# A change to a kernel

A Trainium2 kernel in raw Bass. Each change is traced through the code before it is run; then its result is given, and at the end why.

## The inputs

From the reference program:

~~~python
D_MODEL = 1024
BATCH = 1
SEQ = 256
DEPTH = 2
LRU_WIDTH = D_MODEL // 2
LRU_HEADS = 8
LRU_HEAD_DIM = LRU_WIDTH // LRU_HEADS
CONV_WIDTH = 4
LRU_C = 8.0
RWKV_WIDTH = D_MODEL // 2
RWKV_HEAD_DIM = 64
RWKV_HEADS = RWKV_WIDTH // RWKV_HEAD_DIM
DECAY_LORA = 64
AAA_LORA = 64
GATE_LORA = 128
RWKV_IN = 3 * RWKV_WIDTH + DECAY_LORA + AAA_LORA + GATE_LORA
EVEN_IN = 2 * LRU_WIDTH + RWKV_IN
GN_EPS = 64e-5
DIFF_HEAD_DIM = 64
DIFF_HEADS = D_MODEL // (2 * DIFF_HEAD_DIM)
DIFF_V_DIM = 2 * DIFF_HEAD_DIM
QKV_DIM = 2 * DIFF_HEADS * 2 * DIFF_HEAD_DIM + DIFF_HEADS * DIFF_V_DIM
ROPE_DIM = DIFF_HEAD_DIM // 4
ROPE_THETA = 500000.0
Q_BLOCK = 128
FFN_DIM = 2816
N_EXPERTS = 8
TOP_K = 2
EXPERT_DIM = 3584
RMS_EPS = 1e-6
F32 = jnp.float32
GRID_W = 64
CTX_LEN = 256
QBLK = 128
ROPE_THETA_2 = 10000.0
EPS = 1e-6
POOL_GROUPS = 4
POOL_CH = 64
POOL_DIM = POOL_GROUPS * POOL_CH
POOL_WINDOWS = (2, 4, 8, 16)
HEAD_DIM = 64
GQA_HEADS = 12
GQA_KV_HEADS = 4
MLA_HEADS = 8
MLA_V = 64
def setup_inputs(seed=0):
    out = dict(first_inputs(seed))
    for name, value in second_inputs(seed + 1).items():
        if name != "x":
            out[name + "_2"] = value
    return out
def setup_inputs(seed=0):
    import zlib
    import numpy as np
    out = dict(_drawn_inputs(seed))
    spreads = {}
    factors = {'e_gate_a_b': 8.0,
     'e_gate_x_b': 8.0,
     'e_k_k': 4.963,
     'e_k_a': 2.825,
     'e_gn_w': 3.714,
     'e_gn_b': 3.824,
     'o_k_norm': 3.162,
     'o_lambda_q1': 2.693,
     'o_subln': 3.998,
     'ctx_2': 3.295,
     'l0_ada_b_2': 4.057,
     'l0_norm_mix_2': 5.975,
     'l0_norm_ffn_2': 2.684,
     'l0_pool_scale_2': 5.824,
     'l0_q_gain_2': 8.0,
     'l0_k_gain_2': 8.0,
     'l1_ada_b_2': 4.533,
     'l1_norm_mix_2': 8.0,
     'l1_norm_ffn_2': 2.964,
     'l1_mla_q_a_gain_2': 8.0,
     'l1_mla_kv_a_gain_2': 8.0,
     'l1_mla_w_uq_2': 4.619,
     'l1_mla_q_gain_2': 8.0,
     'l1_mla_k_gain_2': 8.0,
     'l1_na_q_gain_2': 8.0,
     'l1_na_k_gain_2': 8.0,
     'l1_na_rpb_2': 40.765}
    for name, (base, spread) in spreads.items():
        noise = np.random.default_rng([zlib.crc32(name.encode()), seed]).standard_normal(out[name].shape)
        drawn = base * np.exp(spread * noise) if base else spread * noise
        out[name] = jnp.asarray(drawn.astype(out[name].dtype))
    for name, factor in factors.items():
        out[name] = (out[name] * factor).astype(out[name].dtype)
    return out
~~~

## The kernel

This version passes the check below. Parts that the changes do not touch are left out, as marked.

~~~python
import math
import numpy as np
import concourse.bass as bass
from concourse import mybir
from contextlib import ExitStack
P = 128
D = 1024
KD = D // P
T = 256
NT = T // P
F_FFN = 2816
N_EXP = 8
F_EXP = 3584
RING = 4
SLOT = 3 * D
FBLK = 128
NB_FFN = F_FFN // FBLK
# ... lines 18 to 26 left out
COLS = 384
# ... lines 28 to 37 left out
FIRST = {}
# ... lines 39 to 77 left out
def program(nc, x_in, ctx_in, pos_in, pack_in, const_in, band_in, bias_in, stream_in, out):
# ... lines 79 to 85 left out
    MUL, ADD, SUB, MAX, MIN = ALU.mult, ALU.add, ALU.subtract, ALU.max, ALU.min
    ctx = ExitStack()
    with ctx:
        def sb(name, cols, dt=f32):
            return ctx.enter_context(nc.sbuf_tensor(name, [P, cols], dt))
# ... lines 91 to 97 left out
        small = sb("small", 768)
        ARENA = (nc.sbuf_usable_end - 16512) // 4 - (RING * SLOT + 2 * NT * D + N_PACK + N_CONST + 192 + 64 + 768) - 40
        with nc.sbuf_tensor("arena", [P, ARENA], f32) as arena:
# ... lines 101 to 106 stand in the diff
        psum = ctx.enter_context(nc.psum_tensor("psum", [P, 8, 512], f32))
        sems = {}
        def sem(name):
            if name not in sems:
                sems[name] = ctx.enter_context(nc.semaphore(name))
            return sems[name]
# ... lines 113 to 120 left out
        def parts(o, n, spec, **kw):
            base, tile = (0, r_low) if o < LOW else (LOW, r_mid) if o < PARTS0 else (PARTS0, r_high)
            v = tile[:, o - base:o - base + n]
            return v.rearrange(spec, **kw)
        def vec(name, i=0, n=1):
            o = PACK[name][0] + i
            return pack[:, o:o + n]
# ... lines 128 to 135 left out
        x_tm = x[:, :].rearrange("p (j d) -> p j d", j=NT)
# ... lines 137 to 162 left out
        ss, ctx_rstd = sm("ss", 4), sm("ctx_rstd", 2)
        scT = sm("scT", 16)
# ... lines 165 to 175 left out
        def squares_act(act):
            act.activation(eps_root, eps_col, ACT.Sqrt)
            for j in range(NT):
# ... lines 179 to 181 left out
                act.activation(xn[:, j, :], x_tm[:, j, :], ACT.Square, accum_out=ss[:, j:j + 1]).then_inc(sem("x_squares"), 1)
# ... lines 183 to 229 left out
        def rows_lo_dve(dve, src, gain, hi, lo, hi_name, hi0, lo_name, filler, rstd_ctx=None):
            rstd = tokens_root_dve(dve, NT if rstd_ctx is None else 2 * NT)
            dve.tensor_scalar(rows_tm[:, 0, :], src[:, 0, :], rstd[:, 0:1], None, MUL)
            step(dve, dve.tensor_scalar(rows_tm[:, 1, :], src[:, 1, :], rstd[:, 1:2], None, MUL), "norm_xn")
            if rstd_ctx is not None:
                step(dve, dve.tensor_copy(rstd_ctx, rstd[:, NT:2 * NT]), "dve_step")
            filler()
            for half in range(2):
                dve.wait_ge(sem(hi_name), hi0 + half + 1)
                for c in range(4 * half, 4 * half + 4):
                    ins = dve.scalar_tensor_tensor(lo[:, c, :], chunk_ps(c), gain(c), hi[:, c, :].bitcast(f32), MUL, SUB)
                if half or lo_name == "px_lo":
                    ins.then_inc(sem(lo_name), 1)
            dve.sem_inc(sem("norm_half"), 1)
            dve.sem_inc(sem("norm_hT"), 1)
# ... lines 245 to 249 left out
        def idle_pe(pe, n, bank=7):
# ... lines 251 to 260 left out
        O_SPLIT = 11264
        w_hi, w_lo = [parts(O_SPLIT + i * 4 * D, 4 * D, "p (b n) -> p b n", b=2) for i in range(2)]
# ... lines 263 to 274 stand in the diff
            return (nb - 4) // RING, 2 + (nb - 4) // RING * RING
        def gate_up_pe(pe, f, at, i):
# ... lines 277 to 293 stand in the diff
            pe.wait_ge(sem(s + "_h"), blk + 1)
            pe.wait_ge(f["used"][r], turn + 1)
            for j in range(tiles):
                for hf in range(2):
                    dst = psum[:, f["bank"] - 2 * tiles + 2 * j + hf, :]
                    hi, lo = [d[:, i % 4, hf * 512:(hf + 1) * 512] for d in (d_hi, d_lo)]
                    h_hi, h_lo = f["h_hi"][:, b, j * P:(j + 1) * P], f["h_lo"][:, b, j * P:(j + 1) * P]
                    pe.matmul(dst, h_hi, hi, start=first, stop=False)
                    pe.matmul(dst, h_hi, lo, start=False, stop=False)
                    ins = pe.matmul(dst, h_lo, hi, start=False, stop=last)
# ... lines 304 to 306 left out
        def blocks_pe(pe, f, ph, t0, b0, nb, spread):
            def gu(i, it=0):
                gate_up_pe(pe, f, place(ph, t0, b0, i, it), i)
            def dn(i, it=0):
                down_pe(pe, f, place(ph, t0, b0, i, it), i, i == 0, i == nb - 1, i == nb - 1)
            loops, tail = turns(nb)
            gu(0)
            gu(1)
            dn(0)
            with pe.Fori(0, loops) as it:
                for u in range(RING):
                    gu(2 + u, it)
                    dn(1 + u, it)
            for i in range(tail, nb):
                gu(i)
                dn(i - 1)
                if spread and i == tail + 1:
                    spread()
            dn(nb - 1)
        def split_act(act, f, at, i):
            r, turn, blk = at
            act.wait_ge(f["ready"][r], turn * 16 + 16)
            for part in range(2):
                act.activation(w_hi[:, i % 2, part * D:part * D + D], slot_of[r][:, part * D:part * D + D], ACT.Copy)\
                   .then_inc(sem(f["name"] + "_w_hi"), 1)
            if i >= 4 or f.get("ahead"):
                act.wait_ge(sem(f["name"] + "_dn"), blk - 3 + f.get("ahead", 0))
            act.activation(d_hi[:, i % 4, :], slot_of[r][:, 2 * D:3 * D], ACT.Copy).then_inc(sem(f["name"] + "_w_hi"), 1)
# ... lines 335 to 344 stand in the diff
            def stage(i, it=0):
                silu_act(act, f, at(i, it), i)
# ... lines 347 to 356 left out
        def split_dve(dve, f, at, i, first=0, end=3):
            r, turn, blk = at
            for part in range(first, end):
                o = part * D
                hi, lo = [w[:, i % 2, o:o + D] if part < 2 else d[:, i % 4, :] for w, d in ((w_hi, d_hi), (w_lo, d_lo))]
                dve.wait_ge(sem(f["name"] + "_w_hi"), blk * 3 + (part + 1))
                ins = dve.tensor_tensor(lo, slot_of[r][:, o:o + D], hi.bitcast(f32), SUB)
                if part == 1:
                    ins.then_inc(sem(f["name"] + "_w_lo"), 1)
                elif part == 2:
                    ins.then_inc(f["used"][r], 1)
# ... lines 368 to 379 stand in the diff
                return place(ph, t0, b0, i, it)
            def stage(i, it=0):
# ... lines 382 to 390 left out
            for i in range(tail, nb):
                stage(i)
                if spread and i - tail in (0, 1):
                    spread(i - tail)
        swiglu = blocks("ffn", T, 4, O_W, w_ready, w_used, x_hi, x_lo)
        def ffn_at(name, q, i):
            return place(FIRST[name] % RING, FIRST[name] // RING, q * NB_FFN, i, 0)
        def ffn_pe(pe, q, name, spread=None):
            n0 = FIRST[name]
            pe.wait_ge(sem("x_lo"), q + 1)
            blocks_pe(pe, swiglu, n0 % RING, n0 // RING, q * NB_FFN, NB_FFN, spread)
        def ffn_act(act, k, q, name, gain=None):
            n0 = FIRST[name]
            split_act(act, swiglu, ffn_at(name, q, 0), 0)
            if gain:
                rows_hi_act(act, k, gain, x_hi, "x_hi")
            else:
                act.wait_ge(sem("norm_tr"), 4 * k + 4)
                ffn_x_hi_act(act, swiglu, 0, k + 1)
            split_act(act, swiglu, ffn_at(name, q, 1), 1)
            blocks_act(act, swiglu, n0 % RING, n0 // RING, q * NB_FFN, NB_FFN)
        def first_split_dve(dve, name, q):
            split_dve(dve, swiglu, ffn_at(name, q, 0), 0, 0, 2)
        def ffn_norm_dve(dve, k, q, name, src, gain, shift):
            norm_dve(dve, k, src, gain, shift, 0, lambda: first_split_dve(dve, name, q), rooted=True)
        def ffn_x_hi_act(act, f, cond, ready=None):
            for half in range(2):
# ... lines 418 to 420 left out
                act.activation(f["x_hi"][:, ks, :], hT[:, ks, T * cond:T * cond + T], ACT.Copy).then_inc(sem("x_hi"), 1)
        def ffn_x_lo_dve(dve, f, q, cond):
            for half in range(2):
                ks = slice(4 * half, 4 * half + 4)
                dve.wait_ge(sem("x_hi"), 2 * q + half + 1)
                ins = dve.tensor_tensor(f["x_lo"][:, ks, :], hT[:, ks, T * cond:T * cond + T],
                                        f["x_hi"][:, ks, :].bitcast(f32), SUB)
            ins.then_inc(sem("x_lo"), 1)
        def ffn_dve(dve, q, name, spread=None, meanwhile=None):
            n0 = FIRST[name]
            split_dve(dve, swiglu, ffn_at(name, q, 0), 0, 2, 3)
            split_dve(dve, swiglu, ffn_at(name, q, 1), 1)
            if meanwhile:
                meanwhile()
            blocks_dve(dve, swiglu, n0 % RING, n0 // RING, q * NB_FFN, NB_FFN, spread)
        def add_tokens(dve, q, dst, scale_row=None, tmp=None, name="rms_in"):
            for j in range(NT):
                for hf in range(2):
                    if 2 * j + hf < 2 * NT - 1:
                        out_tile_dve(dve)
                    else:
                        dve.wait_ge(sem("ffn_dn"), (q + 1) * NB_FFN)
                    add_half_dve(dve, dst, j, hf, 0, scale_row, tmp, name if hf or name != "rms_in" else "dve_step")
        def out_tile_pe(pe, n0, lhs, j, first, last):
# ... lines 445 to 458 left out
        def out_proj_pe(pe, n0, lhs, tiles):
            for t, j in enumerate(tiles):
                out_tile_pe(pe, n0, lambda k: lhs[:, k, :], j, t == 0, t + 1 == len(tiles))
# ... lines 462 to 475 left out
        def add_tile_dve(dve, dst, j, src, scale_row=None, tmp=None):
# ... lines 477 to 480 left out
        def out_x_dve(dve, n0, scale_row=None, tmp=None, bank=0, halves=True):
            for j in range(NT):
                for hf in range(2):
                    if hf == 0 and (halves or j + 1 < NT):
                        out_tile_dve(dve)
                    elif j + 1 == NT:
                        slot_used(dve, n0 + 2)
                    add_half_dve(dve, x_tm, j, hf, bank, scale_row, tmp, "rms_in" if hf else "dve_step")
        ADA_0 = [0, 1, 4, 6, 10, 11, ADA_SLOTS - ADA_LATE, ADA_SLOTS]
        ADA_SPLIT = ADA_0[3]
        COND_AT = 32 - 2
        cond_z = [ar(o, KD * 62, "p (k n) -> p k n", k=KD) for o in (29200, 25600)]
# ... lines 493 to 499 stand in the diff
            step(dve, dve.tensor_copy(z[:, :, COND_AT:COND_AT + 2], scT.rearrange("p (k n) -> p k n", k=KD)), "ada_z")
        def ada_slot(l, s):
# ... lines 502 to 530 left out
        def ada_mods_dve(dve, l):
            dve.wait_ge(sem("ada_tr"), l + 1)
            b = vec(f"l{l}_ada_b_2", 0, 48).unsqueeze(2).to_broadcast([P, 48, 2])
# ... lines 534 to 538 left out
            for which in range(2):
                g = vec(f"l{l}_norm_{('mix', 'ffn')[which]}_2", 0, 8)
# ... lines 541 to 655 left out
        def lru_dve(dve):
# ... lines 657 to 659 left out
            for c in range(4):
                S(dve.tensor_scalar(u1[:, c, :], pj[:, c, 1:257], vec("e_conv_w", c), vec("e_conv_b", c), MUL, ADD))
            for n in range(1, 4):
                for c in range(4):
                    S(dve.scalar_tensor_tensor(u1[:, c, :], pj[:, c, 1 + n:257 + n], vec("e_conv_w", 4 * n + c),
# ... lines 665 to 686 left out
        def lru_pe(pe):
            pe.wait_ge(sem("lru_dve"), 2)
            for q, name in enumerate(("gate_a", "gate_x")):
# ... lines 690 to 698 stand in the diff
                                         bias=vec(b, c))
            ins.then_inc(sem("lru_act"), 1)
            act.wait_ge(sem("lru_dve"), 3)
            act.activation(u4, u2, ACT.Exp)
# ... lines 703 to 707 left out
        def shift_dve(dve, c0, c1, name):
            for c in range(c0, c1):
                step(dve, dve.scalar_tensor_tensor(ps[:, c, :], pj[:, 8 + c, 3:259], vec("e_shift_mu", c), ps[:, c, :],
# ... lines 711 to 718 left out
        def rwkv_in_dve(dve):
# ... lines 720 to 728 left out
            for c in range(4):
                S(dve.scalar_tensor_tensor(t5[:, c, :], k[:, c, :], vec("e_k_k", c),
# ... lines 731 to 736 left out
            S(dve.tensor_tensor(t2, t4, t2, SUB), "rw_dve")
            dve.wait_ge(sem("rw_act"), RW_A)
            S(dve.tensor_tensor(t1, t1, k, MUL))
            for c in range(4):
                S(dve.scalar_tensor_tensor(nrm[:, c, :], r[:, c, :], vec("e_r_k", c), t1[:, c, :], MUL, MUL),
# ... lines 742 to 754 left out
        def rwkv_keys_act(act):
            act.wait_ge(sem("rw_dve"), RW_K)
            for c in range(4):
                ins = act.activation(nrm[:, c, :], ps[:, 4 + c, :], ACT.Square, scale=vec("e_k_k", c))
# ... lines 759 to 762 left out
               .then_inc(sem("rw_act"), 1)
        def rwkv_in_act(act):
# ... lines 765 to 771 stand in the diff
                                         bias=vec(b, c))
                if q == 0:
# ... lines 774 to 780 stand in the diff
            act.activation(gg, psum[:, 4:6, :].rearrange("p b (c t) -> p (b c) t", c=2), ACT.Copy)\
               .then_inc(sem("rw_act"), 1)
            act.wait_ge(sem("rw_dve"), RW_CUM)
            act.activation(t2, t2, ACT.Exp)
            step(act, act.activation(t6, t4, ACT.Exp), "act_step")
            act.activation(t4, t4, ACT.Exp, scale=-1.0).then_inc(sem("rw_act"), 1)
# ... lines 787 to 795 left out
        def rwkv_in_pe(pe):
# ... lines 797 to 801 left out
            for c in range(4):
                at = (c % 2) * T
                pe.matmul(psum[:, c // 2, at:at + T], w2a2[0:64, c * P:(c + 1) * P], arena[0:64, 0:256],
# ... lines 805 to 817 stand in the diff
            head_sum_pe(pe)
            ada_pe(pe, 0, ADA_0[2], ADA_0[3])
# ... lines 820 to 1046 left out
        def rwkv_out_pe(pe):
# ... lines 1048 to 1052 left out
            n0 = FIRST["e_out"]
            def part(k, j):
# ... lines 1055 to 1099 left out
        def split_proj(tag, name, widths, tiles, n, hi, lo, x, piece0, done, turn=0, mm0=0):
# ... lines 1101 to 1107 left out
        def piece_act(act, f, i):
            src, hi, lo = piece(f, i)
# ... lines 1110 to 1117 left out
        def piece_dve(dve, f, i):
            src, hi, lo = piece(f, i)
            dve.wait_ge(sem("piece_hi"), f["piece0"] + i + 1)
            dve.tensor_tensor(lo, src, hi.bitcast(f32), SUB).then_inc(sem("piece_lo"), 1)
# ... lines 1122 to 1143 left out
        def split_proj_pe(pe, f):
            for s, w in enumerate(f["widths"]):
                if s >= 2:
                    pe.wait_ge(sem(f["tag"] + "_ev"), s - 1)
                for half in range(2):
# ... lines 1149 to 1153 left out
                    for j in range(f["tiles"][s]):
                        dst = psum[:, 4 * ((s + f["turn"]) % 2) + j, 0:w]
                        for k in range(KD // 2):
                            hi, lo = f["hi"][:, b, k * w:(k + 1) * w], f["lo"][:, b, k * w:(k + 1) * w]
# ... lines 1158 to 1161 left out
                    ins.then_inc(w_used[(f["n0"] + s) % RING] if half else sem("piece_mm"), 1)
# ... lines 1163 to 1228 left out
        def diff_cols_act(act):
# ... lines 1230 to 1232 left out
            act.activation(lam2, lam2, ACT.Exp).then_inc(sem("df_sin"), 1)
        def diff_dve(dve):
# ... lines 1235 to 1239 left out
            for s in range(N_QKV):
                for i in next_pieces(qkv_split, s):
                    piece_dve(dve, qkv_split, i)
                if s in (2, 3, 5, 6):
                    part, j = s // 4, (s + 1) % 3 % 2
# ... lines 1245 to 1332 left out
        def diff_pe(pe):
            split_proj_pe(pe, qkv_split)
            for part in range(2):
                pe.wait_ge(sem("df_rope"), part + 1)
                pe.wait_ge(sem("qkv_ev"), N_QKV - 1 + part)
# ... lines 1338 to 1396 left out
        gts = sm("gts", 4)
# ... lines 1398 to 1410 left out
        before = ar(8960, P)
# ... lines 1412 to 1463 left out
        def moe_gate_up_pe(pe, at):
            r, turn, pair = at
            for k in range(KD):
                if k == 0:
                    pe.wait_ge(sem("moe_w_lo"), 3 * pair + 2)
                elif k == 4:
                    pe.wait_ge(sem("moe_w_lo"), 3 * pair + 3)
                hi, lo = [steps_of(w[:, 0, :], k) for w in (wp_hi, wp_lo)]
# ... lines 1472 to 1477 left out
        def moe_transpose_pe(pe, at, p, chunks=(), ctx_parts=()):
# ... lines 1479 to 1493 left out
        def moe_down_pe(pe, at, p):
            r, turn, pair = at
            pe.wait_ge(sem("moe_h"), pair + 1)
            pe.wait_ge(e_used[r + 1], turn + 1)
            for h in range(2):
                for hf in range(2):
                    dst = psum[:, 4 + hf, :]
                    hi, lo = [d[:, 2 * (p % 2) + h, hf * 512:(hf + 1) * 512] for d in (d_hi, d_lo)]
# ... lines 1502 to 1573 left out
        def moe_split_act(act, at, p, first=0, end=6, free=True):
            r, turn, pair = at
            for q in range(first, end):
# ... lines 1577 to 1581 left out
                if q < 4:
                    if free:
                        act.wait_ge(sem("moe_gu"), 4 * pair + (q - 3))
                    dst = steps_of(wp_hi[:, 0, :], 2 * q, 2)
                else:
                    act.wait_ge(sem("moe_dn"), 2 * pair + (q - 7 + AHEAD))
                    dst = d_hi[:, 2 * (p % 2) + q - 4, :]
                act.activation(dst, src, ACT.Copy).then_inc(sem("moe_w_hi"), 1)
        def moe_stage_act(act, at, nxt, p, chunks=(), ctx_parts=(), out=None, xe_next=False):
# ... lines 1591 to 1593 left out
            act.activation(e_silu.rearrange("p (b n) -> p b n", b=2), gate_up[:, :, 0, :], ACT.Silu).then_inc(sem("moe_silu"), 1)
# ... lines 1595 to 1602 left out
            for src, k in zip(spare, chunks):
                act.activation(xe[:, k, :], src, ACT.Copy, scale=vec("o_ln_ffn", k))
# ... lines 1605 to 1616 left out
        def moe_act(act):
            for c in range(KD):
# ... lines 1619 to 1622 left out
                ins = act.activation(hT[:, c, 0:T], chunk_ps(c), ACT.Copy, scale=vec("o_ln_ffn", c))
            ins.then_inc(sem("norm_act"), 1)
            for j in range(NT):
                act.activation(rows_hi(j), xn[:, j, :].rearrange("p (k e) -> p k e", k=KD), ACT.Copy)\
# ... lines 1627 to 1633 stand in the diff
            moe_split_act(act, moe_at(0, 0), 0, 3, 6, False)
            moe_stage_act(act, moe_at(0, 0), moe_at(0, 1), 0)
            def visit(v, more):
# ... lines 1637 to 1649 left out
        def visit_col(v, j):
            return bass.ds(v * NT + j, 1) if not isinstance(v, int) else slice(v * NT + j, v * NT + j + 1)
# ... lines 1652 to 1658 left out
        def moe_xe_dve(dve, v):
            dve.wait_ge(sem("moe_gather"), 2 * v + 1)
            gain = vec("o_ln_ffn", 0, 4).unsqueeze(2).to_broadcast([P, 4, CAP])
# ... lines 1662 to 1666 left out
            dve.tensor_tensor(xe_lo, xe, xe_hi.bitcast(f32), SUB).then_inc(sem("moe_xe"), 1)
        def moe_split_dve(dve, at, p, first=0, end=6):
            r, turn, pair = at
            for q in range(first, end):
                src = piece_of(r, q)
                hi, lo = [steps_of(w[:, 0, :], 2 * q, 2) if q < 4 else d[:, 2 * (p % 2) + q - 4, :]
                          for w, d in ((wp_hi, d_hi), (wp_lo, d_lo))]
                dve.wait_ge(sem("moe_w_hi"), 6 * pair + (q + 1))
                ins = dve.tensor_tensor(lo, src, hi.bitcast(f32), SUB)
# ... lines 1676 to 1679 left out
        def moe_stage_dve(dve, at, nxt, p, out=None, xe_next=None):
# ... lines 1681 to 1685 left out
            if xe_next is not None:
                dve.wait_ge(sem("moe_xe_hi"), xe_next + 2)
                dve.tensor_tensor(xe_lo, xe, xe_hi.bitcast(f32), SUB).then_inc(sem("moe_xe"), 1)
# ... lines 1689 to 1707 left out
        def moe_rows_lo_dve(dve, j):
            dve.wait_ge(sem("moe_rows_hi"), j + 1)
            hi = rows_hi(j).bitcast(f32)
            step(dve, dve.tensor_tensor(xn_lo[:, j, :].rearrange("p (k e) -> p k e", k=KD),
                                        xn[:, j, :].rearrange("p (k e) -> p k e", k=KD), hi, SUB), "dve_step")
        def moe_plan_dve(dve):
# ... lines 1714 to 1732 left out
            for j in range(NT):
                S(dve.tensor_tensor(gts[:, 2 + j:3 + j], top[:, 8 * j + 1:8 * j + 2], top[:, 8 * j:8 * j + 1], SUB),
# ... lines 1735 to 1747 left out
            moe_split_dve(dve, moe_at(0, 0), 0, 2, 3)
        def moe_weights_dve(dve):
# ... lines 1750 to 1756 stand in the diff
            for j in range(NT):
                S(dve.tensor_scalar(oneh, iota8, topf[:, 2 * j + 1:2 * j + 2], gts[:, j:j + 1], ALU.is_equal, MUL))
                S(dve.tensor_scalar(wgt[:, :, j], iota8, topf[:, 2 * j:2 * j + 1], gts[:, 2 + j:3 + j],
# ... lines 1760 to 1764 left out
        def moe_more_visits_dve(dve):
# ... lines 1766 to 1769 left out
            S(dve.tensor_tensor(rank, rank, over, SUB))
# ... lines 1771 to 1833 left out
        def spread_out_dve(dve, q, dst, bank=6):
            dve.wait_ge(sem("spread_ps"), q + 1)
            step(dve, dve.tensor_copy(dst, psum[:, bank:bank + 2, :].rearrange("p b n -> p (b n)")), "spread_ev")
        def spread_dve(dve, q, layer, idx, cond, dst, diag, bank=6):
            spread_diag_dve(dve, layer, idx, cond, diag)
            spread_out_dve(dve, q, dst, bank)
        def spread_pe(pe, q, diag, bank=6):
            pe.wait_ge(sem("spread_diag"), q + 1)
            for b in range(2):
                ins = pe.matmul(psum[:, bank + b, :], cst("ones"), diag[:, 512 * b:512 * b + 512], start=True, stop=True)
            ins.then_inc(sem("spread_ps"), 1)
# ... lines 1845 to 1974 left out
        def l0_piece_act(act, i):
            src, hi, lo = l0_piece(i)
# ... lines 1977 to 1981 left out
        def l0_piece_dve(dve, i):
            src, hi, lo = l0_piece(i)
            dve.wait_ge(sem("piece_hi"), L0_PIECE0 + i + 1)
            dve.tensor_tensor(lo, src, hi.bitcast(f32), SUB).then_inc(sem("piece_lo"), 1)
        def l0_lo_dve(dve, cond, ks, turn):
            dve.wait_ge(sem("l0_x_hi"), turn)
            hi, lo = l0_x[cond]
# ... lines 1989 to 2010 left out
        def l0_unit_pe(pe, u):
# ... lines 2012 to 2016 left out
            for half in range(2):
                i = 2 * q + half
                pe.wait_ge(sem("piece_lo"), L0_PIECE0 + i + 1)
                for j in range(NT):
                    dst = psum[:, l0_bank(q, cond) + j, 0:COLS]
                    tk = slice(j * P, (j + 1) * P)
                    for k in range(KD // 2):
                        kk = half * (KD // 2) + k
                        hi, lo = [t[:, i % 4, k * COLS:(k + 1) * COLS] for t in (l0_hi, l0_lo)]
# ... lines 2026 to 2153 left out
        def l0_dve(dve):
# ... lines 2155 to 2173 left out
            for m in range(2):
                for c in range(2):
                    S(dve.tensor_scalar(mixT[c][:, m * T:m * T + T], psum[:, 3 + m, c * T:c * T + T],
                                        vec("l0_pool_scale_2", c), None, MUL), "pool_yev" if m * c else "dve_step")
# ... lines 2178 to 2183 left out
            def add_x(j):
                add_tile_dve(dve, x_tm, j, psum[:, 2 * j:2 * j + 2, :].rearrange("p b n -> p (b n)"), gB[0], gtmp)
            def ahead():
                split_dve(dve, swiglu, ffn_at("l0_ffn", 1, 0), 0)
# ... lines 2188 to 2192 left out
            norm_dve(dve, 5, xc_tm, lambda c: ge(0, 1, 1, c), lambda c: mod[0][:, 24 + c, 1:2], T, ahead, True, bank=4)
            ffn_x_lo_dve(dve, pair[0], 1, 1)
            split_dve(dve, swiglu, ffn_at("l0_ffn", 1, 1), 1)
# ... lines 2196 to 2199 left out
        def axial_dve(dve, v, groups, width, name, j, half, scratch):
# ... lines 2201 to 2203 left out
            cos, sin = [tab[:, f, :, :].unsqueeze(1).to_broadcast([P, groups, 2, half]) for f in range(2)]
            tmp = [scratch[:, 2 * i * n:2 * (i + 1) * n].rearrange("p (g a d) -> p g a d", g=groups, a=2) for i in range(2)]
            rope_dve(dve, w[:, :, :, 0, :], w[:, :, :, 1, :], cos, sin, tmp, None)
        fB, fdiag, ftmp = ar(8192, 1024), ar(9216, 1024), ar(10240, 1024)
        def gated_ffn_pe(pe, g, q, name):
            ffn_pe(pe, q, name, lambda: spread_pe(pe, g, fdiag))
        def gated_ffn_dve(dve, g, k, q, layer, cond, dst, name):
            ffn_norm_dve(dve, k, q, name, dst, lambda c: ge(layer, 1, cond, c),
                         lambda c: mod[layer][:, 24 + c, cond:cond + 1])
            ffn_x_lo_dve(dve, swiglu, q, 0)
            def spread(turn):
                if turn:
                    spread_out_dve(dve, g, fB)
                else:
                    spread_diag_dve(dve, layer, 5, cond, fdiag)
# ... lines 2219 to 2225 stand in the diff
        ctx_fm = ar(27648, 2048, "p (k t) -> p k t", k=KD)
        def pair_at(i):
            n0 = FIRST["l0_ffn"]
            return place(n0 % RING, n0 // RING, NB_FFN, i, 0)
# ... lines 2230 to 2236 left out
        def pair_pe(pe):
            pe.wait_ge(sem("x_lo"), 2)
            for i in range(N_PAIR):
                half = i // NB_FFN
                if i == NB_FFN:
                    pe.wait_ge(sem("x_lo"), 3)
                gate_up_pe(pe, pair[half], pair_at(i), i)
# ... lines 2244 to 2252 left out
                if i == NB_FFN + 1:
                    pe.wait_ge(sem("pair_sum"), 1)
                if i:
                    b = (i - 1) % NB_FFN
                    down_pe(pe, pair[0], pair_at(i - 1), i - 1, b == 0, b == NB_FFN - 1)
                if i in (2, NB_FFN + 2):
                    if half:
                        pe.wait_ge(sem("pair_ev"), KD)
                    spread_pe(pe, 2 + half, fdiag)
            down_pe(pe, pair[1], pair_at(N_PAIR - 1), N_PAIR - 1, False, True)
        def pair_act(act):
            split_act(act, swiglu, pair_at(0), 0)
# ... lines 2265 to 2269 left out
            for i in range(N_PAIR):
# ... lines 2271 to 2286 left out
                if i == CTX_TURN + KD:
                    act.wait_ge(sem("pair_ev"), 2 * KD)
                    act.activation(x_hi, ctx_fm, ACT.Copy).then_inc(sem("px_hi"), 1)
# ... lines 2290 to 2303 left out
        def pair_dve(dve):
            for i in range(N_PAIR):
                half = i // NB_FFN
                hidden_dve(dve, swiglu, pair_at(i), i)
                if i == NB_FFN:
                    dve.wait_ge(sem("ffn_dn"), 2 * NB_FFN)
# ... lines 2310 to 2321 left out
                if i == CTX_TURN + KD:
                    dve.wait_ge(sem("px_hi"), 3)
                    dve.tensor_tensor(x_lo, ctx_fm, x_hi.bitcast(f32), SUB).then_inc(sem("px_lo"), 1)
# ... lines 2325 to 2333 left out
        l1_hi, l1_lo = [[parts(o, 2 * HALF, "p (b n) -> p b n", b=2) for o in at] for at in ((14976, 21120), (18048, 24192))]
        l1_x = ((low[:, :, T:2 * T], low[:, :, 0:T]), (x_hi, x_lo))
# ... lines 2336 to 2371 left out
        def l1_piece_act(act, i):
            src, hi, lo = l1_piece(i)
# ... lines 2374 to 2380 stand in the diff
            elif i == 10:
                act.wait_ge(sem("piece_mm"), N_QKV + 1)
# ... lines 2383 to 2385 left out
        def l1_piece_dve(dve, i):
            src, hi, lo = l1_piece(i)
            dve.wait_ge(sem("piece_hi"), L1_PIECE0 + i + 1)
            dve.tensor_tensor(lo, src, hi.bitcast(f32), SUB).then_inc(sem("piece_lo"), 1)
        def l1_unit_pe(pe, u):
# ... lines 2391 to 2393 left out
            for half in range(2):
                i = i0 + half
                pe.wait_ge(sem("piece_lo"), L1_PIECE0 + i + 1)
                src, hi, lo = l1_piece(i)
                for j in range(NT):
                    dst = psum[:, bank + j, 0:w]
                    tk = slice(j * P, (j + 1) * P)
                    for k in range(KD // 2):
# ... lines 2402 to 2404 left out
                        pe.matmul(dst, xh[:, kk, tk], lo[:, kw], start=False, stop=False)
# ... lines 2406 to 2610 left out
        def l1_dve(dve):
# ... lines 2612 to 2627 left out
            dve.wait_ge(sem("ffn_dn"), 3 * NB_FFN)
# ... lines 2629 to 2684 left out
        def _(sp):
# ... lines 2686 to 2727 left out
            with sp.Fori(N_EXP - 1, n_visits) as v:
                expert = sp.value_load(plan_i[0:1, bass.ds(v + 1, 1)], min_val=0, max_val=N_EXP - 1)
# ... lines 2730 to 2738 left out
            n0 = FIRST["l1_in"]
            g0 = n0 // RING + 1
# ... lines 2741 to 2744 left out
            for n in [*range(g0 * RING, n0 + 4), n0 + 6, n0 + 7, n0 + 4, n0 + 5, *range(n0 + 8, (g0 + 2) * RING)]:
# ... lines 2746 to 2756 left out
        def _(pe):
# ... lines 2758 to 2767 left out
            rwkv_out_pe(pe)
            ada_pe(pe, 0, ADA_0[6], ADA_0[7])
            norm_pe(pe, 1, rows_tm)
            ada_tr_pe(pe, 0)
            idle_pe(pe, 6)
            ffn_pe(pe, 0, "e_ffn")
            idle_pe(pe, 4)
            norm_pe(pe, 2, rows_tm)
            idle_pe(pe, 4)
            diff_pe(pe)
            idle_pe(pe, 3, 5)
# ... lines 2779 to 2788 left out
        def _(act):
# ... lines 2790 to 2792 left out
            act.activation(lexp, lz, ACT.Exp, scale=-1.0).then_inc(sem("lru_act"), 1)
# ... lines 2794 to 2805 left out
            ffn_act(act, 1, 0, "e_ffn", lambda c: vec("e_ln_ffn", c))
# ... lines 2807 to 2817 left out
            ffn_act(act, 7, 3, "l1_ffn")
        @block.vector
# ... lines 2820 to 2826 stand in the diff
            lru_dve(dve)
            ctx_squares_dve(dve)
            rwkv_keys_dve(dve)
            rwkv_in_dve(dve)
            rwkv_dve(dve)
            rwkv_out_dve(dve)
            def ahead():
                ada_rows_dve(dve)
                first_split_dve(dve, "e_ffn", 0)
            rows_lo_dve(dve, x_tm, lambda c: vec("e_ln_ffn", c), x_hi, x_lo, "x_hi", 0, "x_lo", ahead, ctx_rstd)
            ffn_dve(dve, 0, "e_ffn", None, lambda: ada_mods_dve(dve, 0))
            add_tokens(dve, 0, x_tm)
            rows_lo_dve(dve, x_tm, lambda c: vec("o_ln_mix", c), x_hi, x_lo, "px_hi", 0, "px_lo",
                        lambda: first_pieces_dve(dve, qkv_split, 0, 1))
            dve.wait_ge(sem("ctx_in"), 32)
            diff_dve(dve)
            norm_dve(dve, 3, x_tm, lambda c: vec("o_ln_ffn", c), None, 0, None, rooted=True, shared=True)
            moe_dve(dve)
            norm_dve(dve, 4, x_tm, lambda c: ge(0, 0, 0, c), lambda c: mod[0][:, c, 0:1], 0,
# ... lines 2846 to 2849 left out
            gated_ffn_dve(dve, 5, 7, 3, 1, 0, x_tm, "l1_ffn")
def constants():
# ... lines 2852 to 2873 left out
    for g, w in enumerate((2, 4, 8, 16)):
        lo, hi = np.clip(tok - w // 2, 0, T), np.clip(tok - w // 2 + w, 0, T)
        src = np.arange(T)[:, None]
        band[g] = ((src >= lo) & (src < hi)) / (hi - lo).astype(np.float32) - (src == tok)
# ... lines 2878 to 2905 left out
def stream(i):
    w = np.zeros((N_STREAM, P, SLOT), np.float32)
    def columns(n0, m, widths, nk):
        at = 0
# ... lines 2910 to 2912 left out
    def rows(n0, m):
        for s in range(3):
            part = m[3 * s * P:min(3 * s + 3, KD) * P]
# ... lines 2916 to 2982 left out
~~~

## The check

Each version is built for the chip and then run in the instruction-level simulator with its race detector on. The run must end, and the outputs must be finite and agree with the reference within bounds. A version can fail by a data race, a semaphore race, a deadlock, NaN or inf, wrong values, a read of memory that it has not written, or a refusal by the build. The simulator fills memory that was never written with NaN and refuses most reads of bytes that still belong to an earlier tile. The race detector takes semaphore waits and drains, with what follows from them, as order. Queue order serves between TensorE's matmuls and transposes, except in the row-tile case below; on another engine it does not order a compute instruction's write after an earlier compute instruction's read, whatever the distance. It also counts as data races, when nothing orders them, two engines on one PSUM bank and 32-partition quadrant, reads included; two matmuls from different row tiles of one tiling mode into one bank and quadrant; and two Pool instructions in which different Q7 cores both read or both write the same 16 partitions, the cores being counted from each operand's start partition. A wait on an engine's compute instruction covers its earlier compute instructions. Most reads of SBUF or PSUM bytes last written under another tensor's name are refused, padding included.

## Change 1, to the kernel above

~~~diff
--- before.py
+++ after.py
@@ -101,6 +101,9 @@
             pass
         PARTS0 = 10240
         LOW = 6144
+        R_ALL = 29696
+        with nc.sbuf_tensor("r_all", [P, R_ALL], f32r) as r_all:
+            pass
         r_low = sb("r_low", LOW, f32r)
         r_mid = sb("r_mid", PARTS0 - LOW, f32r)
         r_high = sb("r_high", 29696 - PARTS0, f32r)
@@ -263,12 +266,14 @@
         d_hi, d_lo = [parts(O_SPLIT + (8 + 4 * i) * D, 4 * D, "p (b n) -> p b n", b=4)
                       for i in range(2)]
         x_hi, x_lo = [parts(o, 2048, "p (k t) -> p k t", k=KD) for o in (0, 27648)]
+        def x_parts(k):
+            return bass.AP(tensor=r_all, offset=T * k, ap=[[R_ALL, P], [27648, 2], [1, T]])
         def blocks(name, n, bank, o, ready, used, hi, lo):
             def pair(at):
                 return ar(at, 2 * n, "p (b t) -> p b t", b=2)
             h_hi, h_lo = [parts(PARTS0 + 2 * n * i, 2 * n, "p (b t) -> p b t", b=2) for i in range(2)]
             return {"name": name, "n": n, "bank": bank, "ready": ready, "used": used, "x_hi": hi, "x_lo": lo,
-                    "silu": pair(o), "h": pair(o + 2 * n), "h_hi": h_hi, "h_lo": h_lo}
+                    "x_both": x_parts, "silu": pair(o), "sums": pair(o + 2 * n), "h_hi": h_hi, "h_lo": h_lo}
         def place(ph, t0, b0, i, it):
             return (ph + i) % RING, it + (t0 + (ph + i) // RING), it * RING + (b0 + i)
         def turns(nb):
@@ -277,17 +282,16 @@
             r, turn, blk = at
             s, n, b = f["name"], f["n"], i % 2
             pe.wait_ge(sem(s + "_w_lo"), blk + 1)
-            if i >= 2:
-                pe.wait_ge(sem(s + "_h"), blk - 1)
+            if i >= 1:
+                pe.wait_ge(sem(s + "_sum"), 2 * blk)
             for part in range(2):
                 for k in range(KD):
                     o = part * D + k * P
-                    dst = psum[:, f["bank"] + b, part * n:part * n + n]
+                    dst = psum[:, f["bank"] + part, 0:2 * n]
                     hi, lo = w_hi[:, b, o:o + P], w_lo[:, b, o:o + P]
-                    pe.matmul(dst, hi, f["x_hi"][:, k, :], start=(k == 0), stop=False)
-                    pe.matmul(dst, hi, f["x_lo"][:, k, :], start=False, stop=False)
-                    ins = pe.matmul(dst, lo, f["x_hi"][:, k, :], start=False, stop=(k == KD - 1))
-            ins.then_inc(sem(s + "_gu"), 1)
+                    pe.matmul(dst, hi, f["x_both"](k), start=(k == 0), stop=False)
+                    ins = pe.matmul(dst[:, n:2 * n], lo, f["x_hi"][:, k, :], start=False, stop=(k == KD - 1))
+                ins.then_inc(sem(s + "_gu"), 1)
         def down_pe(pe, f, at, i, first, last, marks=False):
             r, turn, blk = at
             s, b, tiles = f["name"], i % 2, f["n"] // P
@@ -335,10 +339,14 @@
         def silu_act(act, f, at, i):
             r, turn, blk = at
             s, b = f["name"], i % 2
-            act.wait_ge(sem(s + "_gu"), blk + 1)
-            if i >= 2:
-                act.wait_ge(sem(s + "_h"), blk - 1)
-            act.activation(f["silu"][:, b, :], psum[:, f["bank"] + b, 0:f["n"]], ACT.Silu).then_inc(sem(s + "_silu"), 1)
+            if i >= 1:
+                act.wait_ge(sem(s + "_h"), blk)
+            for part in range(2):
+                act.wait_ge(sem(s + "_gu"), 2 * blk + (part + 1))
+                act.activation(f["sums"][:, part, :], psum[:, f["bank"] + part, 0:f["n"]], ACT.Copy)\
+                   .then_inc(sem(s + "_half"), 1)
+            act.wait_ge(sem(s + "_sum"), 2 * blk + 1)
+            act.activation(f["silu"][:, b, :], f["sums"][:, 0, :], ACT.Silu).then_inc(sem(s + "_silu"), 1)
         def blocks_act(act, f, ph, t0, b0, nb):
             def at(i, it=0):
                 return place(ph, t0, b0, i, it)
@@ -368,12 +376,17 @@
         def hidden_dve(dve, f, at, i):
             r, turn, blk = at
             s, n, b = f["name"], f["n"], i % 2
+            for part in range(2):
+                dve.wait_ge(sem(s + "_half"), 2 * blk + (part + 1))
+                dve.tensor_tensor(f["sums"][:, part, :], f["sums"][:, part, :], psum[:, f["bank"] + part, n:2 * n], ADD)\
+                   .then_inc(sem(s + "_sum"), 1)
+            up = f["sums"][:, 1, :]
             dve.wait_ge(sem(s + "_silu"), blk + 1)
-            up = psum[:, f["bank"] + b, n:2 * n]
-            dve.tensor_tensor(f["h"][:, b, :], f["silu"][:, b, :], up, MUL)
-            dve.tensor_tensor(f["h_hi"][:, b, :], f["silu"][:, b, :], up, MUL).then_inc(sem(s + "_h_hi"), 1)
+            dve.wait_ge(sem(s + "_sum"), 2 * blk + 2)
+            dve.tensor_tensor(f["h_hi"][:, b, :], f["silu"][:, b, :], up, MUL)
+            dve.tensor_tensor(up, f["silu"][:, b, :], up, MUL).then_inc(sem(s + "_h_hi"), 1)
             dve.wait_ge(sem(s + "_h_hi"), blk + 1)
-            dve.tensor_tensor(f["h_lo"][:, b, :], f["h"][:, b, :], f["h_hi"][:, b, :].bitcast(f32), SUB)\
+            dve.tensor_tensor(f["h_lo"][:, b, :], up, f["h_hi"][:, b, :].bitcast(f32), SUB)\
                .then_inc(sem(s + "_h"), 1)
         def blocks_dve(dve, f, ph, t0, b0, nb, spread):
             def at(i, it=0):
@@ -493,7 +506,7 @@
         ada_rows = [mat("gate_a")[:, 0:COLS], ar(27648, COLS)]
         def ada_act(act):
             act.wait_ge(sem("head_in"), 32)
-            act.activation(scT, vec("cond", 0, 16), ACT.Silu).then_inc(sem("ada_silu"), 1)
+            act.activation(scT, vec("cond", 0, 16), ACT.Silu).then_inc(sem("small_act"), 1)
         def ada_z_dve(dve, l):
             z = cond_z[l]
             step(dve, dve.memset(z, 0.0), "dve_step")
@@ -690,9 +703,9 @@
                 for c in range(4):
                     ins = pe.matmul(psum[:, 4 + 2 * q + c // 2, (c % 2) * T:(c % 2) * T + T],
                                     mat(name)[:, c * P:(c + 1) * P], u1[:, c, :], start=True, stop=True)
-            ins.then_inc(sem("lru_gates"), 1)
+            ins.then_inc(sem("rw_gates"), 1)
         def lru_act(act):
-            act.wait_ge(sem("lru_gates"), 1)
+            act.wait_ge(sem("rw_gates"), 1)
             for q, (t, b) in enumerate(((u2, "e_gate_a_b"), (u3, "e_gate_x_b"))):
                 for c in range(4):
                     ins = act.activation(t[:, c, :], psum[:, 4 + 2 * q + c // 2, (c % 2) * T:(c % 2) * T + T], ACT.Sigmoid,
@@ -765,7 +778,7 @@
             act.wait_ge(sem("rw_dve"), RW_SHIFT)
             act.activation(arena[0:64, 0:256], ps[0:64, 12, :], ACT.Tanh)
             act.activation(ar(256, 256), ps[:, 13, :], ACT.Sigmoid).then_inc(sem("rw_act"), 1)
-            act.wait_ge(sem("rw_lora"), 1)
+            act.wait_ge(sem("rw_gates"), 2)
             for q, (t, b) in enumerate(((t2, "e_w0"), (t3, "e_a0"))):
                 for c in range(4):
                     ins = act.activation(t[:, c, :], psum[:, 2 * q + c // 2, (c % 2) * T:(c % 2) * T + T], ACT.Sigmoid,
@@ -774,7 +787,7 @@
                     ins.then_inc(sem("rw_act"), 1)
                 else:
                     step(act, ins, "act_step")
-            act.wait_ge(sem("rw_lora"), 2)
+            act.wait_ge(sem("rw_gates"), 3)
             for c in range(4):
                 ins = act.activation(t1[:, c, :], t3[:, c, :], ACT.Identity, bias=omka[:, c:c + 1], scale=vec("e_k_a", c))
             ins.then_inc(sem("rw_act"), 1)
@@ -805,13 +818,13 @@
                           start=True, stop=True)
                 ins = pe.matmul(psum[:, 2 + c // 2, at:at + T], w2a2[64:128, c * P:(c + 1) * P], ps[64:128, 12, :],
                                 start=True, stop=True)
-            ins.then_inc(sem("rw_lora"), 1)
+            ins.then_inc(sem("rw_gates"), 1)
             pe.wait_ge(sem("rw_dve"), RW_KK)
             for c in range(4):
                 at = (c % 2) * T
                 ins = pe.matmul(psum[:, 4 + c // 2, at:at + T], mat("g2")[:, c * P:(c + 1) * P], ar(256, 256),
                                 start=True, stop=True)
-            ins.then_inc(sem("rw_lora"), 1)
+            ins.then_inc(sem("rw_gates"), 1)
             ada_pe(pe, 0, ADA_0[1], ADA_0[2])
             pe.wait_ge(sem("rw_dve"), RW_BONUS)
             pe.wait_ge(sem("rw_act"), RW_GG)
@@ -1627,7 +1640,7 @@
                    .then_inc(sem("moe_rows_hi"), 1)
             moe_split_act(act, moe_at(0, 0), 0, 0, 3, False)
             act.wait_ge(sem("moe_top"), 1)
-            act.activation(gts[:, 0:2], gts[:, 2:4], ACT.Exp).then_inc(sem("moe_exp"), 1)
+            act.activation(gts[:, 0:2], gts[:, 2:4], ACT.Exp).then_inc(sem("small_act"), 1)
             act.activation(junk[:, 0:2], cst("freq")[:, 0:2], ACT.Silu)
             n_more = moe_more(act)
             moe_xe_act(act, 0)
@@ -1750,7 +1763,7 @@
             def S(ins, name="dve_step"):
                 step(dve, ins, name)
             iota8 = cst("iota")[:, 0:N_EXP]
-            dve.wait_ge(sem("moe_exp"), 1)
+            dve.wait_ge(sem("small_act"), 2)
             S(dve.tensor_scalar(gts[:, 2:4], gts[:, 0:2], 1.0, None, ADD))
             S(dve.reciprocal(gts[:, 2:4], gts[:, 2:4]))
             S(dve.tensor_tensor(gts[:, 0:2], gts[:, 0:2], gts[:, 2:4], MUL))
@@ -2219,7 +2232,7 @@
             ffn_dve(dve, q, name, spread)
             add_tokens(dve, q, dst, fB, fdiag, "x_final")
         low = parts(2048, 4096, "p (k t) -> p k t", k=KD)
-        pair = (swiglu, dict(swiglu, x_hi=low[:, :, T:2 * T], x_lo=low[:, :, 0:T]))
+        pair = (swiglu, dict(swiglu, x_hi=low[:, :, T:2 * T], x_lo=low[:, :, 0:T], x_both=lambda k: low[:, k, :]))
         fp_tmp = ar(7168, 1024)
         N_PAIR = 2 * NB_FFN
         X_AT, CTX_TURN = 5, NB_FFN + 5
@@ -2374,7 +2387,7 @@
             if i % 2 == 0:
                 slot_ready(act, n_l1 + L1_ORDER[i // 2])
             if i < 2:
-                act.wait_ge(sem("ffn_gu"), 3 * NB_FFN)
+                act.wait_ge(sem("ffn_gu"), 6 * NB_FFN)
                 act.wait_ge(sem("ffn_dn"), 3 * NB_FFN - 2)
             elif i < 4:
                 act.wait_ge(sem("ffn_dn"), 3 * NB_FFN)
@@ -2820,7 +2833,7 @@
         def _(dve):
             dve.wait_ge(sem("x_in"), 16)
             norm_dve(dve, 0, x_tm, lambda c: vec("e_ln_mix", c), None, 0, lambda: dve.wait_ge(sem("head_in"), 32))
-            dve.wait_ge(sem("ada_silu"), 1)
+            dve.wait_ge(sem("small_act"), 1)
             ada_z_dve(dve, 0)
             cols_dve(dve)
             step(dve, dve.memset(pj[:, :, 0:4], 0.0), "dve_step")
~~~

### Trace

1. The hunks, in order.
- `r_all`: a new f32r tensor name, [128, 29696], opened and closed just before `r_low`, `r_mid`, `r_high`.
- `x_parts(k)`: a hand-built pattern on `r_all`, offset 256k, dims [29696,128], [27648,2], [1,256]. The dict loses "h" and gains "x_both" and "sums" (same arena bytes as "h").
- `gate_up_pe`: banks are now 4+part, 512 columns; two matmuls per k; `ffn_gu` counts twice per block; a new wait on `ffn_sum`.
- `silu_act`: two PSUM copies into `sums`, new `ffn_half`, Silu read from `sums`.
- `hidden_dve`: two adds from PSUM, `ffn_sum`, reordered products, in-place write of `up`.
- `ada_silu` and `moe_exp` merge into `small_act`; `lru_gates` and `rw_lora` merge into `rw_gates`.
- `pair[1]` gets `x_both = low[:, k, :]`.
- `l1_piece_act` waits `ffn_gu` at `6 * NB_FFN`.

2. Build matters. Does `r_all` cost space? It is closed by `pass` at once, and its 29696 columns equal 6144 + 4096 + 19456, the three tensors allocated next, so it lies over them. Is the pattern legal? Dim 0 steps one row; the later step 27648 is below the 32768 that the Trainium skill's page "SBUF — State Buffer" gives as failing the 16-bit field. At k = 7 the last element is 1792 + 27648 + 255 = 29695, inside the row. The output `0:2 * n` is 512 fp32, exactly one bank. Each new add has one PSUM input. Semaphores: three names fewer from the merges... `ada_silu`, `moe_exp`, `lru_gates`, `rw_lora` go (4), `small_act`, `rw_gates`, `ffn_sum`, `ffn_half` come (4), so the count is unchanged. Nothing printed refuses the build.

3. The merged semaphores, met earlier in the run. `small_act`: both increments come from ScalarE, `ada_act` early and `moe_act` far later; VectorE waits 1 before `ada_z_dve` and 2 in `moe_weights_dve`. The second Exp follows `act.wait_ge(sem("moe_top"), 1)`, which VectorE can only raise after passing its wait for 1. Closed.
`rw_gates`: all three increments are on TensorE matmuls, which complete in program order. The waits 1, 2, 3 are all on ScalarE. VectorE runs `lru_dve` before `rwkv_in_dve`, consistent with `lru_pe` giving value 1. The order of `lru_pe` and `rwkv_in_pe` in the TensorE block is in lines left out. Nothing printed contradicts the numbering.

4. Who writes the bytes that `x_parts` reads, and under which name? `x_hi` is `parts(0, 2048, ...)`: offset 0 < LOW, so a view of `r_low`. `x_lo` is `parts(27648, 2048, ...)`: a view of `r_high` at columns 17408 to 19455. For the first FFN, "e_ffn", `rows_lo_dve(dve, x_tm, ..., x_hi, x_lo, "x_hi", 0, "x_lo", ...)` writes `lo[:, c, :]` through `r_high`, and `rows_hi_act(act, k, gain, x_hi, "x_hi")` is handed the `r_low` view. `r_all` appears only in its declaration and in `x_parts`; the diff adds no write through it, and the passing kernel has no such name. So the first new matmul, `pe.matmul(dst, hi, f["x_both"](0), start=True, ...)` at blk 0, part 0, reads columns 0 to 255 and 27648 to 27903 under the name `r_all`, last written under `r_low` and `r_high`. The check refuses most reads of bytes last written under another tensor's name. Had `r_all` landed at some other address, the bytes would still never have been written under it. Does the `arena` overlay excuse it? The printed `arena` reads, such as `arena[0:64, 0:256]`, are written under `arena` itself by the Tanh; the f32r parts are written and read under their own names. The ordering is sound (`pe.wait_ge(sem("x_lo"), 1)`, `ffn_w_lo` ≥ 1), so the read is reached, on every schedule, and is the first new FFN instruction on any engine.

5. Values of the gate/up product, should the read be admitted. For `swiglu`, columns 0:256 gather w_hi·x_hi and columns 256:512 gather w_hi·x_lo plus w_lo·x_hi. For `pair[1]`, `low[:, k, :]` is x_lo then x_hi, so the halves swap, and the second matmul adds w_lo·x_hi to 256:512. The sum of halves is the same three terms. `start` is set only at k = 0, on a matmul that writes the whole bank, so the partial-width matmul accumulates.

6. Counts by hand. Blk 0: TensorE raises `ffn_gu` to 1, 2; ScalarE copies bank 4, bank 5, `ffn_half` 1, 2; VectorE adds, `ffn_sum` 1, 2; Silu waits `ffn_sum` ≥ 1; `ffn_h` becomes 1. Blk 1: TensorE waits `ffn_sum` ≥ 2, so both banks have been read by both engines; ScalarE waits `ffn_h` ≥ 1 before rewriting `sums`. Blk 10: waits 20, then `ffn_gu` 21, 22. Blk 21: waits 42, ends at 44. After three FFNs `ffn_gu` is 132 = 6 × 22, matching the new constant. Bank sharing: the add on bank 4 waits `ffn_half` 1, after the bank 4 copy, while ScalarE is on bank 5. Could it deadlock? `gu(1)` precedes `dn(0)` and needs `hidden_dve(0)`'s adds, which need only `gu(0)` and the copies; `ffn_dve` splits block 1 first. The order inside the `stage` bodies is left out.

7. New neighbours on VectorE. `dve.tensor_tensor(f["h_hi"]..., up, MUL)` reads `up`, and the next instruction, `dve.tensor_tensor(up, f["silu"]..., up, MUL)`, writes it with no wait or drain between. By the check's rule queue order on VectorE does not order a write after an earlier read, so this pair is a data race at blk 0. Its other hazards close: `ffn_sum` ≥ 2·blk+2 orders the read of `up`, and `ffn_h_hi` covers both products before the SUB. This pair runs only after `ffn_gu`, `ffn_half` and `ffn_silu`, all downstream of the matmul in step 4.

8. The dropped waits at i = 0 of later FFNs (blk 22, 66) rely on earlier phases: `x_lo` follows VectorE's finish of the previous FFN. In `pair_pe`, i = 22 keeps the `ffn_sum` wait since i ≥ 1. All of this lies after step 4.

9. Weighing. Two faults stand in the printed lines: the read through `r_all` of bytes written under `r_low` and `r_high`, and the unordered in-place write of `up`. The first is met earlier by dependency, at the first gate matmul of "e_ffn". A refusal by the build of the hand-built moving pattern or of a closed tensor is not shown by any printed line; `arena` is also used after its `with` block closes. The forecast is a refused read of memory belonging to another tensor, with the data race second.

Verdict before the run: it reads memory that it has not written, or goes out of bounds (chance of passing: 4 in 100).

### Result

The version read memory that it had not written, or went out of bounds.

~~~text
RuntimeError: Attempt to read data for sbuf tensor r_all (id: 15) accessed memory that's potentially conflicting with
  - r_low (line 90, 
~~~

## Why change 1 failed

Another version passed the same check. Against the failing version:

~~~diff
--- before.py
+++ after.py
@@ -101,9 +101,6 @@
             pass
         PARTS0 = 10240
         LOW = 6144
-        R_ALL = 29696
-        with nc.sbuf_tensor("r_all", [P, R_ALL], f32r) as r_all:
-            pass
         r_low = sb("r_low", LOW, f32r)
         r_mid = sb("r_mid", PARTS0 - LOW, f32r)
         r_high = sb("r_high", 29696 - PARTS0, f32r)
@@ -266,14 +263,12 @@
         d_hi, d_lo = [parts(O_SPLIT + (8 + 4 * i) * D, 4 * D, "p (b n) -> p b n", b=4)
                       for i in range(2)]
         x_hi, x_lo = [parts(o, 2048, "p (k t) -> p k t", k=KD) for o in (0, 27648)]
-        def x_parts(k):
-            return bass.AP(tensor=r_all, offset=T * k, ap=[[R_ALL, P], [27648, 2], [1, T]])
         def blocks(name, n, bank, o, ready, used, hi, lo):
             def pair(at):
                 return ar(at, 2 * n, "p (b t) -> p b t", b=2)
             h_hi, h_lo = [parts(PARTS0 + 2 * n * i, 2 * n, "p (b t) -> p b t", b=2) for i in range(2)]
             return {"name": name, "n": n, "bank": bank, "ready": ready, "used": used, "x_hi": hi, "x_lo": lo,
-                    "x_both": x_parts, "silu": pair(o), "sums": pair(o + 2 * n), "h_hi": h_hi, "h_lo": h_lo}
+                    "x_both": None, "silu": pair(o), "sums": pair(o + 2 * n), "h_hi": h_hi, "h_lo": h_lo}
         def place(ph, t0, b0, i, it):
             return (ph + i) % RING, it + (t0 + (ph + i) // RING), it * RING + (b0 + i)
         def turns(nb):
@@ -285,11 +280,15 @@
             if i >= 1:
                 pe.wait_ge(sem(s + "_sum"), 2 * blk)
             for part in range(2):
+                dst = psum[:, f["bank"] + part, 0:2 * n]
                 for k in range(KD):
                     o = part * D + k * P
-                    dst = psum[:, f["bank"] + part, 0:2 * n]
                     hi, lo = w_hi[:, b, o:o + P], w_lo[:, b, o:o + P]
-                    pe.matmul(dst, hi, f["x_both"](k), start=(k == 0), stop=False)
+                    if f["x_both"]:
+                        pe.matmul(dst, hi, f["x_both"](k), start=(k == 0), stop=False)
+                    else:
+                        pe.matmul(dst[:, 0:n], hi, f["x_hi"][:, k, :], start=(k == 0), stop=False)
+                        pe.matmul(dst[:, n:2 * n], hi, f["x_lo"][:, k, :], start=False, stop=False)
                     ins = pe.matmul(dst[:, n:2 * n], lo, f["x_hi"][:, k, :], start=False, stop=(k == KD - 1))
                 ins.then_inc(sem(s + "_gu"), 1)
         def down_pe(pe, f, at, i, first, last, marks=False):
@@ -406,12 +405,19 @@
                 if spread and i - tail in (0, 1):
                     spread(i - tail)
         swiglu = blocks("ffn", T, 4, O_W, w_ready, w_used, x_hi, x_lo)
+        def x_rows(at, per_k):
+            def both(k):
+                return bass.AP(tensor=r_low, offset=T * k, ap=[[LOW, P], [at + (per_k - T) * k, 2], [1, T]])
+            return both
+        e_swiglu = dict(swiglu, x_lo=parts(4096, 2048, "p (k t) -> p k t", k=KD), x_both=x_rows(4096, T))
+        l1_swiglu = dict(swiglu, x_lo=parts(2048, 4096, "p (k t) -> p k t", k=KD)[:, :, T:2 * T],
+                         x_both=x_rows(2048 + T, 2 * T))
         def ffn_at(name, q, i):
             return place(FIRST[name] % RING, FIRST[name] // RING, q * NB_FFN, i, 0)
-        def ffn_pe(pe, q, name, spread=None):
+        def ffn_pe(pe, f, q, name, spread=None):
             n0 = FIRST[name]
             pe.wait_ge(sem("x_lo"), q + 1)
-            blocks_pe(pe, swiglu, n0 % RING, n0 // RING, q * NB_FFN, NB_FFN, spread)
+            blocks_pe(pe, f, n0 % RING, n0 // RING, q * NB_FFN, NB_FFN, spread)
         def ffn_act(act, k, q, name, gain=None):
             n0 = FIRST[name]
             split_act(act, swiglu, ffn_at(name, q, 0), 0)
@@ -2219,11 +2225,11 @@
             rope_dve(dve, w[:, :, :, 0, :], w[:, :, :, 1, :], cos, sin, tmp, None)
         fB, fdiag, ftmp = ar(8192, 1024), ar(9216, 1024), ar(10240, 1024)
         def gated_ffn_pe(pe, g, q, name):
-            ffn_pe(pe, q, name, lambda: spread_pe(pe, g, fdiag))
+            ffn_pe(pe, l1_swiglu, q, name, lambda: spread_pe(pe, g, fdiag))
         def gated_ffn_dve(dve, g, k, q, layer, cond, dst, name):
             ffn_norm_dve(dve, k, q, name, dst, lambda c: ge(layer, 1, cond, c),
                          lambda c: mod[layer][:, 24 + c, cond:cond + 1])
-            ffn_x_lo_dve(dve, swiglu, q, 0)
+            ffn_x_lo_dve(dve, l1_swiglu, q, 0)
             def spread(turn):
                 if turn:
                     spread_out_dve(dve, g, fB)
@@ -2783,7 +2789,7 @@
             norm_pe(pe, 1, rows_tm)
             ada_tr_pe(pe, 0)
             idle_pe(pe, 6)
-            ffn_pe(pe, 0, "e_ffn")
+            ffn_pe(pe, e_swiglu, 0, "e_ffn")
             idle_pe(pe, 4)
             norm_pe(pe, 2, rows_tm)
             idle_pe(pe, 4)
@@ -2846,7 +2852,7 @@
             def ahead():
                 ada_rows_dve(dve)
                 first_split_dve(dve, "e_ffn", 0)
-            rows_lo_dve(dve, x_tm, lambda c: vec("e_ln_ffn", c), x_hi, x_lo, "x_hi", 0, "x_lo", ahead, ctx_rstd)
+            rows_lo_dve(dve, x_tm, lambda c: vec("e_ln_ffn", c), x_hi, e_swiglu["x_lo"], "x_hi", 0, "x_lo", ahead, ctx_rstd)
             ffn_dve(dve, 0, "e_ffn", None, lambda: ada_mods_dve(dve, 0))
             add_tokens(dve, 0, x_tm)
             rows_lo_dve(dve, x_tm, lambda c: vec("o_ln_mix", c), x_hi, x_lo, "px_hi", 0, "px_lo",
~~~

The failing version gives `gate_up_pe` one 512-column moving operand through a new name: `bass.AP(tensor=r_all, offset=T * k, ap=[[R_ALL, P], [27648, 2], [1, T]])`. Nothing writes under `r_all`. `x_hi` is `parts(0, 2048, ...)`, a view of `r_low`; `x_lo` is `parts(27648, 2048, ...)`, a view of `r_high`. The deciding rule is the check's own: most reads of bytes last written under another tensor's name are refused, and this matmul operand's is. The message names the pair, `r_all` against `r_low`. It names no instruction; the read is likely `pe.matmul(dst, hi, f["x_both"](k), ...)` at k = 0 of "e_ffn", columns 0 to 255 and 27648 to 27903. The earlier kernel read both halves under the names that wrote them.

The repair deletes `r_all` and `x_parts`. `e_swiglu` moves `x_lo` to `parts(4096, 2048, ...)`, columns 4096 to 6143 of `r_low`, `rows_lo_dve` writes `e_swiglu["x_lo"]`, and `x_rows` builds the pattern on `r_low`. `l1_swiglu` does likewise with step 2304 + 256k, ending at column 6143. `swiglu`, with `"x_both": None`, uses separate matmuls. Writer and reader now share one tensor, which cures it.

The Trainium skill's page "SBUF — State Buffer" says an operand is encoded as a start address with steps. Since 6144 + 4096 + 19456 = 29696, a chip would likely read the intended, semaphore-ordered bytes, so only the checker objects (not run).

The trace in hindsight. Step 4 decided it, with the right cause. Step 7 is false: "this pair is a data race at blk 0". The repair leaves `hidden_dve` alone, so the passing version keeps both products and the detector reports no race there; step 9's "Two faults stand" is one. What a chip does with that pair is not run. Step 2's "three names fewer" is a slip that the step itself corrects: four names go and four come. The run reached the simulator, which settles the doubt over a build refusal. Steps 3 and 6 rested on left-out lines (the order of `lru_pe` and `rwkv_in_pe`, the `stage` bodies); the passing version keeps those semaphores and counts, which settles both for the check.

To carry over. When a change adds a tensor name laid over existing SBUF tensors so that one access pattern can span two operands, find the name under which each byte was last written; the check refuses most such reads unless writer and reader use the same tensor.
